# A change to a kernel

A Trainium2 kernel in raw Bass. Each change is traced through the code before it is run; then its result is given, and at the end why.

## The inputs

From the reference program:

~~~python
D_MODEL = 1024
BATCH = 1
SEQ = 512
DEPTH = 2
CHUNK = 64
Q_BLOCK = 128
HEAD_DIM = 64
N_HEADS_DIFF = 4
DIFF_V_DIM = 2 * HEAD_DIM
N_HEADS_SB = 8
N_HEADS_FOX = 8
W_DIFF = N_HEADS_DIFF * DIFF_V_DIM
W_SB = N_HEADS_SB * HEAD_DIM
W_FOX = N_HEADS_FOX * HEAD_DIM
D_MIX = W_DIFF + W_SB + W_FOX
ROT_DIM = HEAD_DIM // 4
ROPE_THETA = 500000.0
NORM_EPS = 1e-6
IN_SPLITS = [W_DIFF, W_DIFF, W_DIFF, W_DIFF,
             W_SB, W_SB, W_SB, W_SB,
             W_FOX, W_FOX, W_FOX, W_FOX,
             N_HEADS_FOX]
D_IN = sum(IN_SPLITS)
GRID_W = 64
CTX_LEN = 256
N_MIXERS = 4
EPS = 1e-6
NEG_INF = -1e30
F32 = jnp.float32
HY_ORDER = 2
HY_SHORT = 3
HY_EMB = 33
HY_FFN = 64
HY_FAST_DECAY = 0.3
HY_SLOW_DECAY = 1.5
HY_TARGET = 1e-2
HY_SHIFT = 0.05
SW_HQ = 16
SW_HKV = 4
SW_REP = SW_HQ // SW_HKV
SW_HD = 64
SW_WINDOW = 128
SW_BLOCK = SW_WINDOW
ROPE_BASE = 10000.0
GD_H = 8
GD_DK = 128
GD_DV = 128
GD_QK = GD_H * GD_DK
GD_V = GD_H * GD_DV
GD_CONV = 3
GD_CHUNK = 64
def setup_inputs(seed=0):
    out = dict(first_inputs(seed))
    for name, value in second_inputs(seed + 1).items():
        if name != "x":
            out[name + "_2"] = value
    return out
def setup_inputs(seed=0):
    import zlib
    import numpy as np
    out = dict(_drawn_inputs(seed))
    spreads = {}
    factors = {'diff_subln': 3.566,
     'ctx_2': 4.753,
     'ada_b_2': 3.944,
     'norm1_w_2': 8.0,
     'norm2_w_2': 39.707,
     'final_norm_w_2': 8.675,
     'hy_b_in_2': 7.938,
     'hy_short_b_2': 7.566,
     'hy_ffn_b1_2': 5.915,
     'hy_ffn_b2_2': 4.331,
     'hy_sin_freq_2': 8.0,
     'hy_b_out_2': 64.0,
     'sw_sink_2': 8.0}
    for name, (base, spread) in spreads.items():
        noise = np.random.default_rng([zlib.crc32(name.encode()), seed]).standard_normal(out[name].shape)
        drawn = base * np.exp(spread * noise) if base else spread * noise
        out[name] = jnp.asarray(drawn.astype(out[name].dtype))
    for name, factor in factors.items():
        out[name] = (out[name] * factor).astype(out[name].dtype)
    return out
~~~

## The kernel

This version passes the check below. Parts that the changes do not touch are left out, as marked.

~~~python
from contextlib import ExitStack
import math
import numpy as np
import concourse.bass as bass
from concourse import mybir
F32 = mybir.dt.float32
BF16 = mybir.dt.bfloat16
ALU = mybir.AluOpType
ACT = mybir.ActivationFunctionType
AX_X = mybir.AxisListType.X
P = 128
D = 1024
KD = D // P
T = 512
TC = 256
DEPTH = 2
# ... lines 17 to 23 left out
WSLOTS = 6
WCH = 2048
LAYER_COLS = {}
GLOBAL_COLS = {}
def _cols(table, spec):
    at = 0
    for name, n in spec:
        table[name] = (at, n)
        at += n
    return at
N_LV = _cols(LAYER_COLS, [("g_pre", KD), ("g_post", KD), ("subln", 1), ("lam_vec", 4), ("f_bias", 1),
                          ("lam_init", 1), ("one_minus", 1), ("ada_b", 48)])
# ... lines 36 to 42 stand in the diff
    i, j = np.arange(P)[:, None], np.arange(P)[None, :]
    m = lambda ok: np.where(ok, 0.0, NEG).astype(np.float32)
    c["masks"] = np.concatenate([m(j // 64 <= i // 64), m(j < i), m(j <= i), m(j >= i)], axis=1)
    inv = np.float32(500000.0) ** (-np.arange(0, 16, 2, dtype=np.float32) / np.float32(16))
    ang = (np.arange(T, dtype=np.float32)[:, None] * inv[None, :]).astype(np.float32)
    cos, sin = np.cos(ang).T, np.sin(ang).T
    rc, rs = np.ones((64, T), np.float32), np.zeros((64, T), np.float32)
# ... lines 50 to 58 left out
    inv = np.float32(10000.0) ** (-np.arange(16, dtype=np.float32) / np.float32(16))
    ang = np.concatenate([row[:, None] * inv, col[:, None] * inv], axis=-1).astype(np.float32)
    cos, sin = np.cos(ang).T, np.sin(ang).T
    perm = np.zeros((64, 64), np.float32)
    for a in range(32):
# ... lines 64 to 84 stand in the diff
        fw_ = (fr * w).astype(np.float32)
# ... lines 86 to 92 stand in the diff
    c["pair"] = pair
    c["iota"] = np.broadcast_to(np.arange(CAP_L, dtype=np.float32), (P, CAP_L)).copy()
    return c
class Map:
    def __init__(self, at=0):
        self.at = at
    def take(self, n):
        a = self.at
        self.at += n
        return a
class Engine:
# ... lines 104 to 106 left out
        self.last = None
        self.phase = 0
        self.loop = None
    def mark(self, sem=None):
        sem = sem or f"{self.name}_step"
        self.counts[sem] = self.counts.get(sem, 0) + 1
        self.last = (self.sems[sem], self.counts[sem])
        return self.sems[sem]
# ... lines 115 to 117 left out
        self.last = None
# ... lines 119 to 122 left out
def end_phase(A):
    if A.last:
        A.e.wait_ge(*A.last)
    A.e.sem_inc(A.sems["arrived"], 1)
    A.e.wait_ge(A.sems["phase_open"], A.opened())
    A.e.sem_inc(A.sems["resumed"], 1)
def open_next_phase(A):
    A.e.wait_ge(A.sems["arrived"], 3)
    first, last = A.sems["_range"]
    A.e.sem_clear(range(first, last + 1))
    A.e.sem_inc(A.sems["phase_open"], 1)
def nth(who, t):
    return sum(1 for x in who[:t + 1] if x == who[t])
PHASE_SEMS = ["arrived", "pe_step", "act_step", "dve_step", "pool_step",
              "const_in", "const2_in", "psum_full", "act_out", "dve_out", "squares", "squares_v", "stat", "rstd", "scaled", "h_ready",
# ... lines 138 to 144 stand in the diff
        S["phase_open"] = ctx.enter_context(nc.semaphore("phase_open"))
        S["resumed"] = ctx.enter_context(nc.semaphore("resumed"))
        for i in range(WSLOTS):
            S[f"w_in{i}"] = ctx.enter_context(nc.semaphore(f"w_in{i}"))
        S["w_used"] = ctx.enter_context(nc.semaphore("w_used"))
# ... lines 150 to 158 left out
        XT_, CT_, HT_, W_ = total.take(KD * T), total.take(KD * TC), total.take(KD * (T + TC)), total.take(WSLOTS * WCH)
        ID_, ON_, GV_, LV_, LS_, MOD_ = (total.take(P), total.take(P), total.take(N_GV), total.take(N_LV),
# ... lines 161 to 167 left out
        ps = ctx.enter_context(nc.psum_tensor("ps", [P, 8, 512], F32))
        def v(at, *dims, p=P, p0=0):
            n = int(np.prod(dims))
            x = M[p0:p0 + p, at:at + n]
            if len(dims) == 2:
                x = x.rearrange("p (a b) -> p a b", b=dims[1])
            if len(dims) == 3:
                x = x.rearrange("p (a b c) -> p a b c", b=dims[1], c=dims[2])
            return x
# ... lines 177 to 182 left out
        IDENT, ONES = v(ID_, P), v(ON_, P)
        MISC = v(MISC_, 96)
# ... lines 185 to 188 left out
        def gv(name, i=0, n=1, p=P):
            at = GV_ + GLOBAL_COLS[name][0] + i
            return M[0:p, at:at + n]
        def lv(name, i=0, n=1, p=P):
            at = LV_ + LAYER_COLS[name][0] + i
            return M[0:p, at:at + n]
        def mod(layer, which, k, side):
            at = MOD_ + layer * 96 + (which * KD + k) * 2 + side
# ... lines 197 to 200 left out
        mm = nc.tensor.matmul
        tr = nc.tensor.transpose
        act = nc.scalar.activation
        tt, ts, stt = nc.vector.tensor_tensor, nc.vector.tensor_scalar, nc.vector.scalar_tensor_tensor
        class Stream:
# ... lines 206 to 219 left out
            def load(self, src):
                s = self.n % WSLOTS
                self.e.wait_ge(S["w_used"], self.number(1))
                self.e.dma_start(v(W_ + s * WCH, WCH), src).then_inc(S[f"w_in{s}"], 16)
                self.n += 1
# ... lines 225 to 241 left out
                self.e.sem_inc(S["w_used"], halves)
                self.n += halves
        N_HYB = 2 * (12 + 12 + 3)
        EB = 8
# ... lines 246 to 310 left out
        SMALL = MISC[:, 32:96]
        HK = [(kind, which, t) for kind in range(3) for which in "qkvg" for t in range(4)]
# ... lines 313 to 466 left out
            mm(ps[:, 7, :], PERM, rope_tile(r), start=True, stop=True).then_inc(A.mark("e_ready"), 1)
# ... lines 468 to 572 left out
                    nc.vector.tensor_copy(QT[:, h, :], ps[:, 6 + hh % 2, :]).then_inc(A.mark("o_out"), 1)
# ... lines 574 to 692 left out
                nc.vector.tensor_copy(YS[:, b, :], ps[:, b, :]).then_inc(A.mark("a_ready"), 1)
# ... lines 694 to 704 left out
        def act_mod_norm(A, n, sq, rs, layer, which, turn, bank=7):
            L, X, H = side(n)
            act_norm(A, X, sq, rs, L, bank, turn)
            for k in range(KD):
                A.e.wait_ge(S["scaled"], (turn - 1) * KD + k + 1)
                act(H[:, k, :], H[:, k, :], ACT.Identity, bias=mod(layer, which, k, n)).then_inc(A.mark("h_ready"), 1)
        def dve_mod_norm(A, n, sq, rs, layer, which, norm, turn):
            L, X, H = side(n)
            sc = v(MOD_ + layer * 96, 48, 2)[:, (which + 1) * KD:(which + 2) * KD, n]
            g = MISC[:, 40:48]
            dve_squares(A, X, sq)
            stt(g, sc, 1.0, gv(norm, layer * KD, KD), ALU.add, ALU.mult).then_inc(A.mark(), 1)
            dve_recip(A, rs, turn)
            for k in range(KD):
# ... lines 719 to 770 stand in the diff
                    A.e.wait_ge(S["dve_out"], j - 1)
                if j == 0:
                    A.e.wait_ge(S["d_ready"], 1)
# ... lines 774 to 787 stand in the diff
                    s = st.get()
                if j >= 4:
                    A.e.wait_ge(S["act_out"], j - 3)
                for k in range(KD):
# ... lines 792 to 795 left out
                    if k == 0 and j % 4 == 0 and j:
                        m.then_inc(S["w_used"], 2)
# ... lines 798 to 821 stand in the diff
                ts(n, n, -MAGIC, None, ALU.add).then_inc(A.mark(), 1)
                A.e.wait_ge(*A.last)
                stt(x, n, -PI2_HI, x, ALU.mult, ALU.add).then_inc(A.mark(), 1)
                A.e.wait_ge(*A.last)
                stt(x, n, -PI2_LO, x, ALU.mult, ALU.add).then_inc(A.mark(), 1)
# ... lines 827 to 832 stand in the diff
                nc.vector.memset(u[:, L + 1:L + 2], 0.0).then_inc(A.mark("d_ready" if u is y.UT[1] else None), 1)
            for j in range(24):
                u, o = y.UT[j % 2], y.U3[:, j, :]
                A.e.wait_ge(S["act_out"], j + 1)
                ts(o, u[:, 1:L + 1], gv("hy_sw", 24 + j), gv("hy_sb", j), ALU.mult, ALU.add).then_inc(A.mark(), 1)
                A.e.wait_ge(*A.last)
# ... lines 839 to 960 stand in the diff
                if b % 4 == 0:
                    s = st.get()
                for k in range(KD):
                    m = mm(ps[:, b, 0:L], Wc[s][:, k, (b % 4) * P:(b % 4 + 1) * P], src[:, k, :],
                           start=(k == 0), stop=(k == KD - 1))
                    if k == 0 and b == 4:
                        m.then_inc(S["w_used"], 2)
                m.then_inc(A.mark("psum_full"), 1)
# ... lines 969 to 972 left out
        def dve_proj_out(A, n, tmp, layer, bias):
            L, X, _ = side(n)
            for b in range(KD):
                A.e.wait_ge(S["psum_full"], b + 1)
                g = mod(layer, 2, b, n)
                if bias:
                    ts(tmp, ps[:, b, 0:L], gv(bias, b), g, ALU.add, ALU.mult).then_inc(A.mark(), 1)
                    A.e.wait_ge(*A.last)
                    tt(X[:, b, :], X[:, b, :], tmp, ALU.add).then_inc(A.mark(), 1)
                    A.e.wait_ge(*A.last)
                else:
                    stt(X[:, b, :], ps[:, b, 0:L], g, X[:, b, :], ALU.mult, ALU.add).then_inc(A.mark(), 1)
            end_phase(A)
# ... lines 986 to 988 left out
        em.at = B_
# ... lines 990 to 1017 left out
        def act_moe_a(A, m_):
# ... lines 1019 to 1026 left out
            for z, n in enumerate(m_.sides):
                L, _, t0 = m_.side(n)[0:3]
                A.e.wait_ge(S["psum_full"], z + 1)
                act(LOGITS[:, t0 * P:t0 * P + L], ps[0:16, 4 + z, 0:L], ACT.Copy).then_inc(A.mark("act_out"), 1)
            for z, n in enumerate(m_.sides):
                L, _, t0 = m_.side(n)[0:3]
# ... lines 1033 to 1039 left out
        def pe_moe_a(A, m_):
            for z, n in enumerate(m_.sides):
                L, _, H = side(n)
                pe_norm(A, SQM(L), L, 7, z + 1)
            A.e.wait_ge(S["const_in"], 32)
            for z, n in enumerate(m_.sides):
                L, _, H = side(n)
# ... lines 1047 to 1051 left out
            for z, n in enumerate(m_.sides):
                L, _, _ = side(n)
# ... lines 1054 to 1218 left out
                nc.vector.tensor_copy(o, i).then_inc(A.mark("dve_out"), 1)
# ... lines 1220 to 1355 left out
                nc.vector.tensor_copy(m_.XS[e % 2], src).then_inc(A.mark("a_ready"), 1)
# ... lines 1357 to 1457 left out
        def pe_sw_a(A, st):
            pe_norm(A, SQW(T), T, 7, 1)
            for j, (w, n, t) in enumerate(SWT):
                L, _, H = side(n)
# ... lines 1462 to 1603 left out
        def dve_sw_c(A):
            def evac_o(gi):
# ... lines 1606 to 1608 left out
                src = ps[h:h + 64, 7, :].rearrange("p (a b q) -> p a b q", a=2, b=2)
# ... lines 1610 to 1649 left out
        def act_final(A):
            act_norm(A, XT, v(AR_, KD, T), v(AR_ + 4096, T), T, 7, 1)
            for k in range(0, KD, 2):
                A.e.wait_ge(S["a_ready"], k + 2)
                A.e.dma_start(out[:, k:k + 2, :], HTL[:, k:k + 2, :]).then_inc(S["stored"], 16)
            A.e.wait_ge(S["stored"], 16 * KD // 2)
        def dve_final(A):
            dve_squares(A, XT, v(AR_, KD, T))
            dve_recip(A, v(AR_ + 4096, T), 1)
# ... lines 1659 to 1665 stand in the diff
        @block.sync
        def _(sp):
# ... lines 1668 to 1676 left out
            with sp.Fori(0, DEPTH) as l:
                st.enter(l, N_HYB)
                wi, wo, wa = (a[n][bass.ds(l, 1)] for n in ("w_in", "w_out", "ada_w_2"))
                for c in range(12):
                    for w in (wi, wa):
                        for half in range(2):
                            st.load(w[:, 2 * c + half].rearrange("o p n -> (o p) n"))
# ... lines 1684 to 1692 stand in the diff
            for c in range(6):
                st.load(a["sw_w_in_2"][c])
# ... lines 1695 to 1698 left out
        def _(e):
            A = Engine(e, "pe", S)
            st = Stream(e)
            e.sem_inc(S["w_used"], WSLOTS)
# ... lines 1703 to 1713 left out
            A.e.wait_ge(S["a_ready"], 2)
# ... lines 1715 to 1722 left out
            A.leave(DEPTH)
            st.leave(DEPTH)
# ... lines 1725 to 1733 stand in the diff
            pe_sw_c(A)
            pe_proj_out(A, st, OS, T)
# ... lines 1736 to 1738 left out
        def _(e):
# ... lines 1740 to 1756 left out
            e.dma_start(CT, a["ctx"]).then_inc(S["const_in"], 16)
            e.wait_ge(S["const_in"], 16)
# ... lines 1759 to 1767 stand in the diff
            act_sw_c(A)
            end_phase(A)
# ... lines 1770 to 1772 left out
        def _(e):
# ... lines 1774 to 1788 left out
                dve_hyb_out(A)
            A.leave(DEPTH)
# ... lines 1791 to 1800 stand in the diff
            dve_proj_out(A, 0, None, 1, None)
            moe(MOES[1])
            dve_final(A)
        @block.gpsimd
        def _(e):
            A = Engine(e, "pool", S)
            open_next_phase(A)
# ... lines 1808 to 1814 stand in the diff
                    open_next_phase(A)
                with e.Fori(0, TURNS) as i:
# ... lines 1817 to 1821 left out
def pack_vectors(inp):
    f = lambda x: np.asarray(x, np.float32)
    col = lambda x: f(x).reshape(-1, P).T
    def short(x):
        x = f(x)
        o = np.zeros((P, x.shape[-1]), np.float32)
        o[:x.shape[0]] = x
        return o
# ... lines 1830 to 1838 left out
        lvs.append(np.concatenate([parts[n] for n in LAYER_COLS], axis=1))
# ... lines 1840 to 1843 left out
    one0 = np.zeros((P, 1), np.float32)
    one0[0] = 1
    dft = lambda L: np.concatenate([np.where(one0 > 0, 1.0, 2.0) / (2 * L), np.full((P, 1), 2.0) / (2 * L)], axis=1)
    g = {
        "c": cc, "pick": pick,
        "norm1": np.concatenate([col(inp["norm1_w_2"][l]) for l in range(2)], axis=1),
        "norm2": np.concatenate([col(inp["norm2_w_2"][l]) for l in range(2)], axis=1),
# ... lines 1851 to 1859 stand in the diff
            np.ascontiguousarray(np.concatenate(lvs, axis=1), dtype=np.float32))
WEIGHTS = ["hy_ffn_w1_2", "hy_ffn_w2_2", "hy_ffn_w3_2", "hy_filter_bias_2", "moe_router_2"]
# ... lines 1862 to 1871 left out
    for at, (x, y, cx, cy) in enumerate(((g, u, 0, 0), (g, u, 1, 1), (d, d, 0, 1))):
        for half in range(2):
# ... lines 1874 to 1877 left out
def prepare(inputs):
    gvec, lvec = pack_vectors(inputs)
    arrays = {n: np.ascontiguousarray(np.asarray(inputs[n])) for n in WEIGHTS}
    f = lambda n: np.asarray(inputs[n], np.float32)
    w_in = f("w_in")
# ... lines 1883 to 1885 left out
    arrays["ada_w_2"] = np.ascontiguousarray(
        f("ada_w_2").reshape(DEPTH, KD, P, 3, WCH).transpose(0, 3, 1, 2, 4).reshape(DEPTH, 3 * KD, P, WCH))
    for n in ("hy_w_in_2", "hy_w_out_2", "sw_w_in_2", "sw_w_out_2"):
# ... lines 1889 to 1894 stand in the diff
    for n, x in shape_constants().items():
        arrays["k_" + n] = np.ascontiguousarray(x)
    return arrays
def kernel(**inputs):
    import concourse.bacc as bacc
    from concourse.bass_utils import run_bass_kernel_spmd
    arrays = prepare(inputs)
# ... lines 1902 to 1908 left out
~~~

## The check

Each version is built for the chip and then run in the instruction-level simulator with its race detector on. The run must end, and the outputs must be finite and agree with the reference within bounds. A version can fail by a data race, a semaphore race, a deadlock, NaN or inf, wrong values, a read of memory that it has not written, or a refusal by the build. The simulator fills memory that was never written with NaN and refuses most reads of bytes that still belong to an earlier tile. The race detector takes semaphore waits and drains, with what follows from them, as order. Queue order serves between TensorE's matmuls and transposes, except in the row-tile case below; on another engine it does not order a compute instruction's write after an earlier compute instruction's read, whatever the distance. It also counts as data races, when nothing orders them, two engines on one PSUM bank and 32-partition quadrant, reads included; two matmuls from different row tiles of one tiling mode into one bank and quadrant; and two Pool instructions in which different Q7 cores both read or both write the same 16 partitions, the cores being counted from each operand's start partition. A wait on an engine's compute instruction covers its earlier compute instructions. Most reads of SBUF or PSUM bytes last written under another tensor's name are refused, padding included.

## Change 1, to the kernel above

~~~diff
--- before.py
+++ after.py
@@ -36,7 +36,7 @@
 N_GV = _cols(GLOBAL_COLS, [("c", 2 * KD), ("pick", 2), ("norm1", 2 * KD), ("norm2", 2 * KD), ("final", KD),
                            ("hy_b_in", 24), ("hy_sw", 72), ("hy_sb", 24), ("hy_b_out", KD),
                            ("ffn_b1", 1), ("ffn_b2", 1), ("freq", 2), ("sink", 16),
-                           ("not0", 1), ("is0", 1), ("dft_l", 2), ("dft_c", 2)])
+                           ("dft_l", 2), ("dft_c", 2)])
 def shape_constants():
     c = {}
     c["ident"] = np.eye(P, dtype=np.float32)
@@ -64,21 +64,19 @@
         perm[a, a + 32] = perm[a + 32, a] = 1
     c["axial"] = np.concatenate([two(np.concatenate([cos, cos])), two(np.concatenate([-sin, sin])), blk(perm)],
                                 axis=1).astype(np.float32)
-    f = np.arange(T)
-    th = 2 * np.pi * ((f[:, None] * f[None, :]) % (2 * T)) / (2 * T)
     tiled = lambda a: a.reshape(-1, P, a.shape[1]).transpose(1, 0, 2).reshape(P, -1)
-    c["dft"] = np.concatenate([tiled(np.cos(th)), tiled(-np.sin(th))], axis=1).astype(np.float32)
     for n, L in (("l", T), ("c", TC)):
-        t = np.arange(L)
-        g = np.arange(P)
-        th = 2 * np.pi * ((t[:, None] * g[None, :]) % (2 * L)) / (2 * L)
-        fw = -np.sin(th)
-        fw[:, 0] = np.where(t % 2, -1.0, 1.0)
-        ny = np.zeros((L, P))
-        ny[:, 0] = 2 * fw[:, 0]
-        c[f"fs0_{n}"] = tiled(fw).astype(np.float32)
-        c[f"gs0_{n}"] = np.ascontiguousarray(fw.T).astype(np.float32)
-        c[f"nyq_{n}"] = tiled(ny).astype(np.float32)
+        half = L // 2
+        even, odd, t, s = 2 * np.arange(half), 2 * np.arange(half) + 1, np.arange(half), np.arange(half + 1)
+        turn = lambda f, x: 2 * np.pi * ((x[:, None] * f[None, :]) % (4 * L)) / (4 * L)
+        fwd = [np.cos(turn(even, 2 * t + 1)), np.cos(turn(odd, 2 * t + 1)),
+               np.sin(turn(even, 2 * t + 1)), np.sin(turn(odd, 2 * t + 1))]
+        fwd[2][:, 0] = np.where(t % 2, -1.0, 1.0)
+        inv = [np.cos(turn(2 * s, even)), np.cos(turn(2 * s, odd)), np.sin(turn(2 * s, even)), np.sin(turn(2 * s, odd))]
+        inv[2][0] = 0.0
+        c[f"fwd_{n}"] = np.concatenate([tiled(x) for x in fwd], axis=1).astype(np.float32)
+        c[f"inv_{n}"] = np.concatenate([tiled(x) for x in inv], axis=1).astype(np.float32)
+        c[f"alt_{n}"] = np.where(s % 2, -1.0, 1.0)[None].astype(np.float32)
         tt = np.linspace(0.0, 1.0, L, dtype=np.float32)[:, None]
         w = (np.float32(2.0 * math.pi) * np.arange(L, dtype=np.float32)[:, None] / np.float32(L)).astype(np.float32)
         fr = np.linspace(1e-4, 15, 16, dtype=np.float32)[None, :]
@@ -86,7 +84,10 @@
         z = np.concatenate([tt, np.cos(fw_), -np.sin(fw_)], axis=-1)
         c[f"pos_{n}"] = np.ascontiguousarray(z.T).astype(np.float32)
         deltas = np.abs(np.linspace(math.log(1e-2) / 1.5, math.log(1e-2) / 0.3, D, dtype=np.float32))
-        c[f"win_{n}"] = (np.exp(-tt * deltas) + np.float32(0.05)).astype(np.float32)
+        win = np.zeros((L + 1, D), np.float32)
+        win[:L] = np.exp(-tt * deltas) + np.float32(0.05)
+        four = np.stack([win[t], win[t + 1], win[L - 1 - t], win[L - t]], axis=1)
+        c[f"win_{n}"] = np.ascontiguousarray(four.reshape(-1, P, 4, 2, 512).transpose(3, 0, 1, 2, 4).reshape(-1, P, WCH))
     pair = np.zeros((P, 2 * CAP_C), np.float32)
     for q in range(4):
         pair[q * CAP_C:(q + 1) * CAP_C, (q // 2) * CAP_C:(q // 2 + 1) * CAP_C] = np.eye(CAP_C)
@@ -138,7 +139,8 @@
               "scores", "maxima", "probs", "weights", "turned", "turned_out", "o_full", "o_out",
               "a_ready", "b_ready", "c_ready", "d_ready", "e_ready", "f_ready", "g_ready",
               "ctx_full", "ctx_out", "ctx_turned", "ctx_silu", "ctx_hidden", "ctx_o_full", "ctx_o_out",
-              "i_ready", "j_ready", "k_ready", "m_ready", "n_ready"]
+              "i_ready", "j_ready", "k_ready", "m_ready", "n_ready",
+              "filter_in", "filter_full", "filter_used", "filter_folded", "data_folded", "product_read", "copied"]
 def build(nc, a, out):
     with ExitStack() as ctx:
         S = {}
@@ -719,52 +721,92 @@
                 stt(H[:, k, :], X[:, k, :], g[:, k:k + 1], rs, ALU.mult, ALU.mult).then_inc(A.mark("scaled"), 1)
             A.e.wait_ge(*A.last)
         ym = Map(AR_)
-        U3_, DC_, DS_ = ym.take(24 * 512), ym.take(2048), ym.take(2048)
-        FS_, GS_, NY_, KS_ = ym.take(512), ym.take(512), ym.take(512), ym.take(4096)
-        WIN_, H2_, T_, W3_, FB_ = ym.take(1024), ym.take(512), ym.take(1024), ym.take(1024), ym.take(512)
+        U3_, FWD_, INV_, ALT_ = ym.take(24 * 512), ym.take(4 * 2 * 256), ym.take(4 * 2 * 257), ym.take(257)
+        KS_, HE_, H2_, HR_ = ym.take(4096), ym.take(4096), ym.take(513), ym.take(513)
+        W3_, FB_ = ym.take(512), ym.take(512)
         assert ym.at <= AR_END, ym.at
-        DC, DS = v(DC_, 4, 512), v(DS_, 4, 512)
         FB = v(FB_, 512, p=1)
-        UT_ = KS_
+        UNITS = [(0, 0), (1, 0), (0, 1), (1, 1)]
+        HEP, HEM, HOM, HOP = 2, 3, 1, 0
+        FILTER_OF = (HEP, HEM, HOM, HOP)
+        DATA_OF = (0, 1, 1, 0)
         class Hy:
             def __init__(s, n):
                 s.n = n
                 s.L = L = (T, TC)[n]
+                s.H = L // 2
                 s.tag = "lc"[n]
-                s.nt = L // P
-                s.step = T // L
+                s.ne = L // P // 2
                 s.U3 = v(U3_, 24, L)
-                s.FS, s.NY = v(FS_, s.nt, P), v(NY_, s.nt, P)
-                s.GS = v(GS_, L)
-                s.UT = [v(UT_ + i * 516, L + 2) for i in range(2)]
-                s.H2 = v(H2_, L, p=64)
-                s.H1 = v(H2_, L, p=64)
-                s.HE, s.HO, s.HB = (v(HT_ + i * 2048, 4, 512) for i in range(3))
+                s.FWD = v(FWD_, 4, s.ne * s.H).rearrange("p a (t f) -> p a t f", f=s.H)
+                s.INV = v(INV_, 4, s.ne * (s.H + 1)).rearrange("p a (f t) -> p a f t", t=s.H + 1)
+                s.ALT = v(ALT_, s.H + 1, p=1)
+                s.HE = v(HE_, 4, s.ne * 512).rearrange("p a (t n) -> p a t n", n=512)
+                s.H2, s.HR = v(H2_, L + 1), v(HR_, L + 1)
+                other = (HT_, HT_ + 2048)[n]
+                s.KS = [v(KS_, 4 * s.ne, 512), v(other, 4 * s.ne, 512)]
+                s.Q_ = (HT_ + KD * T, HT_)[n]
+                s.Q = v(s.Q_, 4, 512)
+                s.FOLD = v(s.Q_, 8, s.H).rearrange("p (a b) t -> p a b t", a=2)
+                s.UT = [v(KS_ + i * 516, L + 2) for i in range(2)]
             def natural(s, c):
-                return v(U3_ + 4 * c * s.L, s.nt, 512)
-            def fwd(s, table, t, f):
-                lo = f * P * s.step
-                return table[:, t, lo:lo + P * s.step:s.step]
-            def inv(s, table, f):
-                return table[:, f, 0:T:s.step]
-        def load_filter_out(e, sem, c, o):
+                return v(U3_ + 4 * c * s.L, 2 * s.ne, 512)
+        HYENAS = [Hy(0), Hy(1)]
+        HY_SLOTS = [12 + 4 * y.ne + 4 for y in HYENAS]
+        def window_slot(e, y, n, j):
+            at = DEPTH * N_HYB + sum(HY_SLOTS[:y.n]) + 12 + n * y.ne + j
+            e.wait_ge(S[f"w_in{at % WSLOTS}"], 16 * (at // WSLOTS + 1))
+            return v(W_ + at % WSLOTS * WCH, 4, 512)
+        def load_filter_out(e, sem, n):
+            c, o = UNITS[n]
             for d in range(2):
                 lo = o * 2048 + d * 1024 + c * 512
-                e.dma_start(v(W3_ + d * 512, 512, p=64), a["hy_ffn_w3_2"][:, lo:lo + 512]).then_inc(sem, 16)
+                e.dma_start(v(W3_, 512, p=64, p0=64 * d), a["hy_ffn_w3_2"][:, lo:lo + 512]).then_inc(sem, 16)
             e.dma_start(FB, a["hy_filter_bias_2"][o:o + 1, c * 512:(c + 1) * 512]).then_inc(sem, 16)
+        def pe_filter(A, y, j, m, bank):
+            r = 64 * (m % 2)
+            lo = j * P
+            h = (y.H2, y.H2, y.HR, y.HR)[m]
+            lo += (0, 1, 1, 0)[m]
+            mm(ps[:, bank, :], h[r:r + 64, lo:lo + P], v(W3_, 512, p=64, p0=r), start=True, stop=True)\
+                .then_inc(A.mark("filter_full"), 1)
+        def dve_filter(A, y, n, j, done, bank, biased=None):
+            w = window_slot(A.e, y, n, j)
+            for m in range(4):
+                A.e.wait_ge(S["filter_full"], done + m + 1)
+                tt(y.HE[:, m, j, :], ps[:, bank + m, :], w[:, m, :], ALU.mult).then_inc(A.mark("filter_used"), 1)
+            if j == 0:
+                A.e.wait_ge(*A.last)
+                tt(y.HE[0:1, 0, 0, :], y.HE[0:1, 0, 0, :], FB, ALU.add).then_inc(A.mark(biased), 1)
+        def dve_filter_fold(A, y, j, half):
+            ra, rb, rc, rd = (y.HE[:, m, j, :] for m in range(4))
+            x0, x1 = y.Q[:, 0, :], y.Q[:, 1, :]
+            A.e.wait_ge(*A.last)
+            if half == 0:
+                tt(x0, ra, rb, ALU.add).then_inc(A.mark(), 1)
+                tt(x1, ra, rb, ALU.subtract).then_inc(A.mark(), 1)
+                A.e.wait_ge(*A.last)
+                tt(ra, rc, rd, ALU.add).then_inc(A.mark(), 1)
+                tt(rb, rc, rd, ALU.subtract).then_inc(A.mark(), 1)
+            else:
+                tt(rc, x0, ra, ALU.add).then_inc(A.mark(), 1)
+                tt(rd, x0, ra, ALU.subtract).then_inc(A.mark(), 1)
+                A.e.wait_ge(*A.last)
+                tt(ra, x1, rb, ALU.add).then_inc(A.mark(), 1)
+                tt(rb, x1, rb, ALU.subtract).then_inc(A.mark("filter_folded"), 1)
         def act_hy_a(A, y):
             e = A.e
             L = y.L
-            pairs = [(v(DC_, 4096), a["k_dft"]), (v(FS_, y.nt * P), a[f"k_fs0_{y.tag}"]),
-                     (v(NY_, y.nt * P), a[f"k_nyq_{y.tag}"]), (v(GS_, L), a[f"k_gs0_{y.tag}"]),
-                     (v(W3_, L, p=33), a[f"k_pos_{y.tag}"]), (v(W3_ + 512, 64, p=33), a["hy_ffn_w1_2"]),
-                     (v(W3_ + 576, 64, p=64), a["hy_ffn_w2_2"])]
+            pairs = [(v(FWD_, 4 * y.ne * y.H), a[f"k_fwd_{y.tag}"]), (v(INV_, 4 * y.ne * (y.H + 1)), a[f"k_inv_{y.tag}"]),
+                     (y.ALT, a[f"k_alt_{y.tag}"]),
+                     (v(HR_, L, p=33), a[f"k_pos_{y.tag}"]), (v(FB_, 64, p=33), a["hy_ffn_w1_2"]),
+                     (v(FB_ + 64, P, p=64), a["hy_ffn_w2_2"])]
             for dst, src in pairs:
                 e.dma_start(dst, src).then_inc(S["const_in"], 16)
-            act_mod_norm(A, y.n, v(KS_, KD, L), v(T_, L), 0, 0, 1)
+            act_mod_norm(A, y.n, v(KS_, KD, L), v(y.Q_, L), 0, 0, 1)
             for r in range(2):
                 A.e.wait_ge(S["b_ready"], r + 1)
-                act(y.H2, v(T_, L, p=64), ACT.Sin).then_inc(A.mark("c_ready"), 1)
+                act(v(H2_, L, p=(64, P)[r]), v(y.Q_, L, p=(64, P)[r]), ACT.Sin).then_inc(A.mark("c_ready"), 1)
             for j in range(24):
                 A.e.wait_ge(S["psum_full"], j + 1)
                 if j >= 2:
@@ -774,14 +816,14 @@
                 act(y.UT[j % 2][:, 1:L + 1], ps[:, j % 4, 0:L], ACT.Identity, bias=gv("hy_b_in", j)).then_inc(A.mark("act_out"), 1)
                 if j == 3:
                     A.e.wait_ge(S["e_ready"], 2)
-                    load_filter_out(e, S["const_in"], 0, 0)
-            A.e.wait_ge(S["const_in"], 16 * 10)
+                    load_filter_out(e, S["const_in"], 0)
+            A.e.wait_ge(S["const_in"], 16 * 9)
             end_phase(A)
         def pe_hy_a(A, y, st):
             L = y.L
             pe_norm(A, v(KS_, KD, L), L, 7, 1)
-            A.e.wait_ge(S["const_in"], 16 * 7)
-            mm(ps[0:64, 6, 0:L], v(W3_ + 512, 64, p=33), v(W3_, L, p=33), start=True, stop=True).then_inc(A.mark("e_ready"), 1)
+            A.e.wait_ge(S["const_in"], 16 * 6)
+            mm(ps[0:64, 6, 0:L], v(FB_, 64, p=33), v(HR_, L, p=33), start=True, stop=True).then_inc(A.mark("e_ready"), 1)
             _, _, H = side(y.n)
             for j in range(24):
                 if j % 4 == 0:
@@ -798,24 +840,35 @@
                 m.then_inc(A.mark("psum_full"), 1)
                 if j == 1:
                     A.e.wait_ge(S["c_ready"], 1)
-                    mm(ps[0:64, 5, 0:L], v(W3_ + 576, 64, p=64), y.H1, start=True, stop=True).then_inc(A.mark("e_ready"), 1)
+                    mm(ps[:, 5, 0:L], v(FB_ + 64, P, p=64), v(H2_, L, p=64), start=True, stop=True).then_inc(A.mark("e_ready"), 1)
+                for t in range(y.ne):
+                    if j == FILTER_AT[t]:
+                        if t == 0:
+                            A.e.wait_ge(S["const_in"], 16 * 9)
+                            A.e.wait_ge(S["i_ready"], 1)
+                        for m in range(4):
+                            if t:
+                                A.e.wait_ge(S["filter_used"], m + 1)
+                            pe_filter(A, y, t, m, 4 + m)
                 if j == 23:
                     st.done(A)
                 elif j % 4 == 3:
                     st.next()
             end_phase(A)
+        FILTER_AT = (17, 19)
         MAGIC = 1.5 * 2.0 ** 23
         PI2_HI = 6.28125
         PI2_LO = TWO_PI - PI2_HI
         PI_IN = 3.1415925
         def dve_hy_a(A, y):
             L = y.L
-            dve_mod_norm(A, y.n, v(KS_, KD, L), v(T_, L), 0, 0, "norm1", 1)
-            x, n = v(T_, L, p=64), v(T_ + 512, L, p=64)
+            dve_mod_norm(A, y.n, v(KS_, KD, L), v(y.Q_, L), 0, 0, "norm1", 1)
             for r in range(2):
                 A.e.wait_ge(S["e_ready"], r + 1)
-                src = ps[0:64, 6 - r, 0:L]
-                ts(x, src, gv("ffn_b1" if r == 0 else "ffn_b2", p=64), gv("freq", r, p=64), ALU.add, ALU.mult).then_inc(A.mark(), 1)
+                rows = (64, P)[r]
+                x, n = v(y.Q_, L, p=rows), v(y.Q_ + 512, L, p=rows)
+                src = ps[0:rows, 6 - r, 0:L]
+                ts(x, src, gv("ffn_b1" if r == 0 else "ffn_b2", p=rows), gv("freq", r, p=rows), ALU.add, ALU.mult).then_inc(A.mark(), 1)
                 A.e.wait_ge(*A.last)
                 ts(n, x, 1 / TWO_PI, MAGIC, ALU.mult, ALU.add).then_inc(A.mark(), 1)
                 A.e.wait_ge(*A.last)
@@ -827,6 +880,9 @@
                 A.e.wait_ge(*A.last)
                 ts(x, x, PI_IN, -PI_IN, ALU.min, ALU.max).then_inc(A.mark("b_ready"), 1)
                 A.e.wait_ge(S["c_ready"], r + 1)
+            nc.vector.memset(y.H2[:, L:L + 1], 0.0).then_inc(A.mark(), 1)
+            A.e.wait_ge(*A.last)
+            nc.vector.tensor_copy(y.HR, y.H2[:, ::-1]).then_inc(A.mark("i_ready"), 1)
             A.e.wait_ge(S["stat"], 1)
             for u in y.UT:
                 nc.vector.memset(u[:, 0:1], 0.0).then_inc(A.mark(), 1)
@@ -839,122 +895,180 @@
                 stt(o, u[:, 0:L], gv("hy_sw", j), o, ALU.mult, ALU.add).then_inc(A.mark(), 1)
                 A.e.wait_ge(*A.last)
                 stt(o, u[:, 2:L + 2], gv("hy_sw", 48 + j), o, ALU.mult, ALU.add).then_inc(A.mark("dve_out"), 1)
-            end_phase(A)
-        def act_hy_b(A, y, c, o):
-            e = A.e
-            for t in range(y.nt):
-                if t >= 2:
-                    A.e.wait_ge(S["dve_out"], t - 1)
-                e.dma_start(v(WIN_ + (t % 2) * 512, 512),
-                            a[f"k_win_{y.tag}"][t * P:(t + 1) * P, c * 512:(c + 1) * 512])\
-                    .then_inc(S[("m_ready", "n_ready")[t % 2]], 16)
-            A.e.wait_ge(S["turned"], y.nt)
-            for t in range(y.nt):
-                act(y.natural(c)[:, t, :], ps[:, t, :], ACT.Copy).then_inc(A.mark("turned_out"), 1)
-            if (c, o) != (1, 1):
-                A.e.wait_ge(S["dve_out"], y.nt)
-                load_filter_out(e, S["i_ready"], c + o, 1 - o)
-            for f in range(2 * y.nt):
-                A.e.wait_ge(S["psum_full"], f + 1)
-                act(v(KS_, 8, 512)[:, f, :], ps[:, f % 4, :], ACT.Copy,
-                           scale=gv("dft_" + y.tag, 0 if f % y.nt == 0 else 1)).then_inc(A.mark("act_out"), 1)
-            if (c, o) != (1, 1):
-                A.e.wait_ge(S["i_ready"], 48)
-            end_phase(A)
-        def pe_hy_b(A, y, c, o):
-            nt = y.nt
-            for t in range(nt):
-                if t >= 2:
-                    A.e.wait_ge(S["dve_out"], t - 1)
-                for d in range(2):
-                    m = mm(ps[:, 4 + 2 * (t % 2) + d, :], y.H2[:, t * P:(t + 1) * P], v(W3_ + d * 512, 512, p=64),
-                           start=True, stop=True)
-                m.then_inc(A.mark("a_ready"), 1)
-                if t == 1:
-                    for tn in range(nt):
-                        for b in range(4):
-                            m = tr(ps[:, tn, b * P:(b + 1) * P], y.U3[:, c * 4 + b, tn * P:(tn + 1) * P], IDENT)
-                        m.then_inc(A.mark("turned"), 1)
-            A.e.wait_ge(S["dve_out"], nt)
-            for g in range(2 * nt):
-                f = g % nt
-                if g == 0:
-                    A.e.wait_ge(S["turned_out"], nt)
-                if g >= 4:
-                    A.e.wait_ge(S["act_out"], g - 3)
-                for t in range(nt):
-                    if g < nt:
-                        m = mm(ps[:, g % 4, :], y.fwd(DC, t, f), y.HE[:, t, :], start=(t == 0), stop=(t == nt - 1))
-                    elif f:
-                        m = mm(ps[:, g % 4, :], y.fwd(DS, t, f), y.HO[:, t, :], start=(t == 0), stop=(t == nt - 1))
+                for t in range(y.ne):
+                    if j == FILTER_AT[t] + 1:
+                        dve_filter(A, y, 0, t, 4 * t, 4)
+                        dve_filter_fold(A, y, t, 0)
+                        dve_filter_fold(A, y, t, 1)
+            end_phase(A)
+        LAST = len(UNITS) - 1
+        def pe_hy_b(A, y, st):
+            ne = y.ne
+            def spectrum(n):
+                A.e.wait_ge(S["filter_folded"], ne * n)
+                A.e.sem_inc(S["w_used"], ne)
+                st.n += ne
+                if n:
+                    A.e.wait_ge(S["turned_out"], 2 * ne * n)
+                for i in range(4 * ne):
+                    kind, g = i // ne, i % ne
+                    if i >= 4:
+                        A.e.wait_ge(S["act_out"], 4 * ne * n + i - 3)
+                    for t in range(ne):
+                        m = mm(ps[:, i % 4, :], y.FWD[:, kind, t, g * P:(g + 1) * P], y.HE[:, FILTER_OF[kind], t, :],
+                               start=(t == 0), stop=(t == ne - 1))
+                    m.then_inc(A.mark("psum_full"), 1)
+            def filters(n):
+                A.e.wait_ge(S["filter_in"], 48 * n)
+                A.e.wait_ge(S["act_out"], 4 * ne * n)
+                for j in range(ne):
+                    for m in range(4):
+                        if j:
+                            A.e.wait_ge(S["filter_used"], 4 * (ne * (n - 1) + j - 1) + m + 1)
+                        pe_filter(A, y, j, m, m)
+            def turn(n):
+                A.e.wait_ge(S["data_folded"], n + 1)
+                if n < LAST:
+                    A.e.wait_ge(S["filter_used"], 4 * ne * (n + 1))
+                else:
+                    A.e.wait_ge(S["act_out"], 4 * ne * (n + 1))
+                for j in range(2 * ne):
+                    for b in range(4):
+                        m = tr(ps[:, j, b * P:(b + 1) * P], y.FOLD[:, j // ne, b, j % ne * P:(j % ne + 1) * P], IDENT)
+                    m.then_inc(A.mark("turned"), 1)
+            def data(n):
+                c, o = UNITS[n]
+                A.e.wait_ge(S["turned_out"], 2 * ne * (n + 1))
+                if n:
+                    A.e.wait_ge(S["o_out"], 4 * n)
+                for i in range(2 * ne):
+                    if i >= 2:
+                        A.e.wait_ge(S["product_read"], 2 * ne * n + i - 1)
+                    for part in range(2):
+                        kind = 2 * part + i // ne
+                        g = i % ne
+                        for t in range(ne):
+                            m = mm(ps[:, 4 + 2 * (i % 2) + part, :], y.FWD[:, kind, t, g * P:(g + 1) * P],
+                                   y.natural(c)[:, DATA_OF[kind] * ne + t, :], start=(t == 0), stop=(t == ne - 1))
+                    m.then_inc(A.mark("c_ready"), 1)
+            def inverse(n):
+                KS = y.KS[n % 2]
+                for b in range(4):
+                    bank = 4 + 2 * (b % 2)
+                    cols = slice(b * P, (b + 1) * P)
+                    sums = [ps[:, bank, 0:y.H + 1], ps[:, bank + 1, 0:y.H + 1]]
+                    if b >= 2:
+                        A.e.wait_ge(S["o_out"], 4 * n + b - 1)
+                    for i in range(2 * ne):
+                        if b == 0:
+                            A.e.wait_ge(S["d_ready"], 2 * ne * n + i + 1)
+                        kind, g = i // ne, i % ne
+                        mm(sums[kind], KS[:, i, cols], y.INV[:, kind, g, :], start=(i == 0), stop=(i == 2 * ne - 1))
+                        m = mm(sums[1 - kind], KS[:, 2 * ne + i, cols], y.INV[:, 2 + kind, g, :],
+                               start=(i == 0), stop=(i == 2 * ne - 1))
+                        if i == 0:
+                            mm(sums[0], KS[0:1, 2 * ne, cols], y.ALT, start=False, stop=False)
+                    m.then_inc(A.mark("o_full"), 1)
+            for n in range(-1, LAST + 1):
+                if n >= 0:
+                    data(n)
+                if n < LAST:
+                    spectrum(n + 1)
+                if n + 2 <= LAST:
+                    filters(n + 2)
+                if n < LAST:
+                    turn(n + 1)
+                if n >= 0:
+                    inverse(n)
+            end_phase(A)
+        def act_hy_b(A, y):
+            ne = y.ne
+            load_filter_out(A.e, S["filter_in"], 1)
+            for n in range(-1, LAST + 1):
+                if n < LAST:
+                    KS = y.KS[(n + 1) % 2]
+                    if n >= 1:
+                        A.e.wait_ge(S["o_full"], 4 * n)
+                    for i in range(4 * ne):
+                        A.e.wait_ge(S["psum_full"], 4 * ne * (n + 1) + i + 1)
+                        act(KS[:, i, :], ps[:, i % 4, :], ACT.Copy,
+                            scale=gv("dft_" + y.tag, 0 if i in (0, 2 * ne) else 1)).then_inc(A.mark("act_out"), 1)
+                    if n + 3 <= LAST:
+                        A.e.wait_ge(S["filter_full"], 4 * ne * (n + 2))
+                        A.e.wait_ge(S["b_ready"], n + 2)
+                        load_filter_out(A.e, S["filter_in"], n + 3)
+                    c = UNITS[n + 1][0]
+                    for j in range(2 * ne):
+                        A.e.wait_ge(S["turned"], 2 * ne * (n + 1) + j + 1)
+                        act(y.natural(c)[:, j, :], ps[:, j, :], ACT.Copy).then_inc(A.mark("turned_out"), 1)
+                if n >= 0:
+                    for b in range(4):
+                        A.e.wait_ge(S["o_full"], 4 * n + b + 1)
+                        if b >= 2:
+                            A.e.wait_ge(S["o_out"], 4 * n + b - 1)
+                        act(y.Q[:, 2 + b % 2, 0:y.H + 1], ps[:, 5 + 2 * (b % 2), 0:y.H + 1], ACT.Copy)\
+                            .then_inc(A.mark("copied"), 1)
+            end_phase(A)
+        def dve_hy_b(A, y):
+            ne, L, H = y.ne, y.L, y.H
+            def products(n):
+                KS = y.KS[n % 2]
+                q = [y.Q[:, i, :] for i in range(4)]
+                A.e.wait_ge(S["act_out"], 4 * ne * (n + 1))
+                for i in range(2 * ne):
+                    A.e.wait_ge(S["c_ready"], 2 * ne * n + i + 1)
+                    bank = 4 + 2 * (i % 2)
+                    ur, ui = ps[:, bank, :], ps[:, bank + 1, :]
+                    kr, ki = KS[:, i, :], KS[:, 2 * ne + i, :]
+                    tt(q[0], ur, kr, ALU.mult).then_inc(A.mark(), 1)
+                    tt(q[1], ui, ki, ALU.mult).then_inc(A.mark(), 1)
+                    tt(q[2], ur, ki, ALU.mult).then_inc(A.mark(), 1)
+                    tt(q[3], ui, kr, ALU.mult).then_inc(A.mark("product_read"), 1)
+                    A.e.wait_ge(*A.last)
+                    tt(kr, q[0], q[1], ALU.subtract).then_inc(A.mark(), 1)
+                    if i == 0:
+                        tt(ki, q[2], q[3], ALU.add).then_inc(A.mark(), 1)
+                        A.e.wait_ge(*A.last)
+                        nc.vector.tensor_copy(kr[0:1], q[0][0:1]).then_inc(A.mark(), 1)
+                        ts(ki[0:1], q[1][0:1], -1.0, None, ALU.mult).then_inc(A.mark("d_ready"), 1)
                     else:
-                        mm(ps[:, g % 4, :], y.FS[:, t, :], y.HO[:, t, :], start=(t == 0), stop=False)
-                        m = mm(ps[:, g % 4, :], y.NY[:, t, :], y.HB[:, t, :], start=False, stop=(t == nt - 1))
-                m.then_inc(A.mark("psum_full"), 1)
-            A.e.wait_ge(S["act_out"], 2 * nt)
-            for f in range(nt):
-                if f >= 2:
-                    A.e.wait_ge(S["b_ready"], f - 1)
-                for part in range(2):
-                    for t in range(nt):
-                        w = y.fwd(DC, t, f) if part == 0 else y.fwd(DS, t, f) if f else y.FS[:, t, :]
-                        m = mm(ps[:, 2 * (f % 2) + part, :], w, y.natural(c)[:, t, :], start=(t == 0), stop=(t == nt - 1))
-                m.then_inc(A.mark("c_ready"), 1)
-            A.e.wait_ge(S["d_ready"], nt)
-            for b in range(4):
-                for f in range(2 * nt):
-                    rhs = y.inv(DC, f) if f < nt else y.GS if f == nt else y.inv(DS, f - nt)
-                    m = mm(ps[:, 4 + b, 0:y.L], v(KS_, 8, 512)[:, f, b * P:(b + 1) * P], rhs,
-                           start=(f == 0), stop=(f == 2 * nt - 1))
-                m.then_inc(A.mark("o_full"), 1)
-            end_phase(A)
-        def dve_hy_b(A, y, c, o):
-            nt = y.nt
-            KS = v(KS_, 8, 512)
-            t0, t1 = v(T_, 512), v(T_ + 512, 512)
-            for t in range(nt):
-                w = v(WIN_ + (t % 2) * 512, 512)
-                A.e.wait_ge(S["a_ready"], t + 1)
-                A.e.wait_ge(S[("m_ready", "n_ready")[t % 2]], 16 * (t // 2 + 1))
-                fw, bw = ps[:, 4 + 2 * (t % 2), :], ps[:, 5 + 2 * (t % 2), :]
-                hb = y.HB[:, t, :]
-                tt(t0, fw, w, ALU.mult).then_inc(A.mark(), 1)
-                if t == 0:
-                    stt(hb, bw, gv("not0"), w, ALU.mult, ALU.mult).then_inc(A.mark(), 1)
+                        tt(ki, q[2], q[3], ALU.add).then_inc(A.mark("d_ready"), 1)
                     A.e.wait_ge(*A.last)
-                    tt(t0[0:1], t0[0:1], FB, ALU.add).then_inc(A.mark(), 1)
-                else:
-                    tt(hb, bw, w, ALU.mult).then_inc(A.mark(), 1)
-                A.e.wait_ge(*A.last)
-                tt(y.HE[:, t, :], t0, hb, ALU.add).then_inc(A.mark(), 1)
-                tt(y.HO[:, t, :], t0, hb, ALU.subtract).then_inc(A.mark("dve_out"), 1)
-                A.e.wait_ge(*A.last)
-            krp, kip = y.HO[:, 0, :], y.HO[:, 1, :]
-            A.e.wait_ge(S["act_out"], nt + 1)
-            A.e.wait_ge(S["psum_full"], 2 * nt)
-            ts(kip, KS[:, nt, :], gv("not0"), None, ALU.mult).then_inc(A.mark(), 1)
-            ts(krp, KS[:, 0, :], gv("not0"), None, ALU.mult).then_inc(A.mark(), 1)
-            A.e.wait_ge(*A.last)
-            stt(krp, KS[:, nt, :], gv("is0"), krp, ALU.mult, ALU.add).then_inc(A.mark(), 1)
-            A.e.wait_ge(*A.last)
-            q = [t0, t1, v(WIN_, 512), v(WIN_ + 512, 512)]
-            A.e.wait_ge(S["act_out"], 2 * nt)
-            for f in range(nt):
-                A.e.wait_ge(S["c_ready"], f + 1)
-                ur, ui = ps[:, 2 * (f % 2), :], ps[:, 2 * (f % 2) + 1, :]
-                kr, ki = KS[:, f, :], KS[:, nt + f, :]
-                kr_i, ki_ = (krp, kip) if f == 0 else (kr, ki)
-                tt(q[0], ur, kr, ALU.mult).then_inc(A.mark(), 1)
-                tt(q[1], ui, ki_, ALU.mult).then_inc(A.mark(), 1)
-                tt(q[2], ur, ki_, ALU.mult).then_inc(A.mark(), 1)
-                tt(q[3], ui, kr_i, ALU.mult).then_inc(A.mark("b_ready"), 1)
-                A.e.wait_ge(*A.last)
-                tt(kr, q[0], q[1], ALU.subtract).then_inc(A.mark(), 1)
-                tt(ki, q[2], q[3], ALU.add).then_inc(A.mark("d_ready"), 1)
-                A.e.wait_ge(*A.last)
-            for b in range(4):
-                A.e.wait_ge(S["o_full"], b + 1)
-                tt(y.U3[:, c * 4 + b, :], ps[:, 4 + b, 0:y.L], y.U3[:, 8 * (o + 1) + c * 4 + b, :], ALU.mult).then_inc(A.mark(), 1)
+            def fold(n):
+                c = UNITS[n][0]
+                for b in range(4):
+                    u = y.U3[:, 4 * c + b, :]
+                    tt(y.FOLD[:, 0, b, :], u[:, 0:H], u[:, H:L][:, ::-1], ALU.add).then_inc(A.mark(), 1)
+                    tt(y.FOLD[:, 1, b, :], u[:, 0:H], u[:, H:L][:, ::-1], ALU.subtract)\
+                        .then_inc(A.mark("data_folded" if b == 3 else None), 1)
+            def filters(n):
+                A.e.wait_ge(S["psum_full"], 4 * ne * n)
+                for j in range(ne):
+                    dve_filter(A, y, n, j, 4 * (ne * (n - 1) + j), 0, "b_ready")
+            def gate(n, b):
+                c, o = UNITS[n]
+                z = y.U3[:, 4 * c + b, :]
+                pa, pb = ps[:, 4 + 2 * (b % 2), 0:H + 1], y.Q[:, 2 + b % 2, 0:H + 1]
+                A.e.wait_ge(S["copied"], 4 * n + b + 1)
+                tt(z[:, 0:H], pa[:, 1:H + 1], pb[:, 1:H + 1], ALU.add).then_inc(A.mark(), 1)
+                tt(z[:, H:L][:, ::-1], pa[:, 0:H], pb[:, 0:H], ALU.subtract).then_inc(A.mark("o_out"), 1)
+                A.e.wait_ge(*A.last)
+                tt(z, z, y.U3[:, 8 * (o + 1) + 4 * c + b, :], ALU.mult).then_inc(A.mark(), 1)
+            for n in range(-1, LAST + 1):
+                if n >= 0:
+                    products(n)
+                if n < LAST:
+                    fold(n + 1)
+                if n + 2 <= LAST:
+                    filters(n + 2)
+                if n < 0:
+                    A.e.wait_ge(S["turned"], 2 * ne)
+                for b in range(4):
+                    if n >= 0:
+                        gate(n, b)
+                    if n + 2 <= LAST and b < 2 * ne:
+                        dve_filter_fold(A, y, b // 2, b % 2)
+                A.e.wait_ge(*A.last)
             end_phase(A)
         def pe_proj_out(A, st, src, L):
             for b in range(KD):
@@ -1659,7 +1773,6 @@
             for k in range(KD):
                 stt(HTL[:, k, :], XT[:, k, :], gv("final", k), v(AR_ + 4096, T), ALU.mult, ALU.mult)\
                     .then_inc(A.mark("a_ready"), 1)
-        HYENAS = [Hy(0), Hy(1)]
         MOES = [Moe(0), Moe(1)]
         H_PHASES = 3
         TURNS = N_EXP // EB
@@ -1684,9 +1797,12 @@
                 for c in range(6):
                     st.load(wo[:, c].rearrange("o p n -> (o p) n"))
             st.leave(DEPTH)
-            for _y in HYENAS:
+            for y in HYENAS:
                 for c in range(12):
                     st.load(a["hy_w_in_2"][c])
+                for c, _o in UNITS:
+                    for j in range(y.ne):
+                        st.load(a[f"k_win_{y.tag}"][c * y.ne + j])
                 for c in range(4):
                     st.load(a["hy_w_out_2"][c])
             experts(0)
@@ -1725,9 +1841,7 @@
             end_phase(A)
             for y in HYENAS:
                 pe_hy_a(A, y, st)
-                for c in range(2):
-                    for o in range(2):
-                        pe_hy_b(A, y, c, o)
+                pe_hy_b(A, y, st)
                 pe_proj_out(A, st, y.U3, y.L)
             moe(MOES[0])
             pe_sw_a(A, st)
@@ -1759,9 +1873,7 @@
             end_phase(A)
             for y in HYENAS:
                 act_hy_a(A, y)
-                for c in range(2):
-                    for o in range(2):
-                        act_hy_b(A, y, c, o)
+                act_hy_b(A, y)
                 end_phase(A)
             moe(MOES[0])
             act_sw_a(A)
@@ -1791,10 +1903,8 @@
             end_phase(A)
             for y in HYENAS:
                 dve_hy_a(A, y)
-                for c in range(2):
-                    for o in range(2):
-                        dve_hy_b(A, y, c, o)
-                dve_proj_out(A, y.n, v(T_, y.L), 0, "hy_b_out")
+                dve_hy_b(A, y)
+                dve_proj_out(A, y.n, v(y.Q_, y.L), 0, "hy_b_out")
             moe(MOES[0])
             dve_sw_a(A)
             dve_sw_c(A)
@@ -1808,7 +1918,7 @@
             with e.Fori(0, DEPTH) as l:
                 for _p in range(H_PHASES):
                     open_next_phase(A)
-            for _p in range(1 + 2 * (1 + 4 + 1)):
+            for _p in range(1 + 2 * 3):
                 open_next_phase(A)
             for layer in range(2):
                 for _p in range(3):
@@ -1851,9 +1961,9 @@
         "final": col(inp["final_norm_w_2"]), "hy_b_in": col(inp["hy_b_in_2"]),
         "hy_sw": np.concatenate([col(inp["hy_short_w_2"][i]) for i in range(3)], axis=1),
         "hy_sb": col(inp["hy_short_b_2"]), "hy_b_out": col(inp["hy_b_out_2"]),
-        "ffn_b1": short(f(inp["hy_ffn_b1_2"])[:, None]), "ffn_b2": short(f(inp["hy_ffn_b2_2"])[:, None]),
-        "freq": short(f(inp["hy_sin_freq_2"]).T), "sink": np.broadcast_to(f(inp["sw_sink_2"])[None], (P, 16)),
-        "not0": 1 - one0, "is0": one0, "dft_l": dft(T), "dft_c": dft(TC),
+        "ffn_b1": short(f(inp["hy_ffn_b1_2"])[:, None]), "ffn_b2": short(np.tile(f(inp["hy_ffn_b2_2"]), 2)[:, None]),
+        "freq": short(np.tile(f(inp["hy_sin_freq_2"]).T, (2, 1))), "sink": np.broadcast_to(f(inp["sw_sink_2"])[None], (P, 16)),
+        "dft_l": dft(T), "dft_c": dft(TC),
     }
     gvec = np.concatenate([g[n] for n in GLOBAL_COLS], axis=1)
     return (np.ascontiguousarray(gvec, dtype=np.float32),
@@ -1889,6 +1999,7 @@
         arrays[n] = column_slots(f(n))
     arrays["moe_w"] = np.stack([expert_slots(f("moe_w_gate_2")[l], f("moe_w_up_2")[l], f("moe_w_down_2")[l])
                                 for l in range(DEPTH)])
+    arrays["hy_ffn_w2_2"] = np.tile(f("hy_ffn_w2_2"), (1, 2))
     arrays["x"] = transposed(inputs["x"][0])
     arrays["ctx"] = transposed(inputs["ctx_2"][0])
     arrays["k_gvec"], arrays["k_lvec"] = gvec, lvec
~~~

### Trace

1. Hunks in order.
   - `GLOBAL_COLS` drops `not0` and `is0`. Constants become `fwd_*`, `inv_*`, `alt_*` and a four-way windowed `win_*`. Seven phase semaphores are added.
   - The `ym` map is rebuilt: `HE_`, `HR_`, `FWD_`, `INV_`, `ALT_`. `KS[1]` and `Q` move into `HT_`.
   - New helpers are `window_slot`, `pe_filter`, `dve_filter` and `dve_filter_fold`.
   - The hy_a functions compute the first filter in banks 4-7. The hy_b functions become one phase over four `UNITS`, pipelined.
   - The sync engine streams window tiles through the `W_` ring. The phase count becomes `1 + 2 * 3`. Host packing tiles `ffn_b2`, `freq` and `w2` to 128 rows.

2. Phase and load counts. Per hyena the phases are hy_a, hy_b and proj_out, three, matching `1 + 2 * 3`. `const_in` takes 6 loads, then 3 from `load_filter_out`. The latter are issued only after `e_ready` 2, which itself follows PE's wait for 96, so neither 96 nor 144 can be met by the wrong increments. `FB_` first holds `w1` and `w2`. Both matmuls have finished by `e_ready` 2, so overwriting is ordered.

3. Space. Old `ym` is 26112 words. The new sum is 12288 + 2048 + 2056 + 257 + 4096 + 4096 + 513 + 513 + 512 + 512 = 26891. Growth is 779 words, 3116 bytes a partition. `AR_END` is in left-out lines, so the assert cannot be settled here.

4. Window ring. `N_HYB` is 54, so hyena 0 starts at slot 108 and its first window is slot 120: ring slot 0, wait 16*21 = 336. Can it deadlock at j = 18? Window index 12 needs 7 freed slots and index 13 needs 8. PE frees 2 each at j = 4, 8, 12, 16, which makes 8 before the filters at j = 17 and 19. Window indices 14 to 17 need j = 20 or `st.done`. No cycle is visible; the `Stream` internals are left out. `spectrum(n)` returns `ne` slots after `filter_folded` reaches `ne * n`, past DVE's window reads.

5. Filter matmuls in hy_a. Banks 4+m use rows 0 or 64. Bank 5 earlier took the second FFN product on row tile 0, and m = 1 writes it from row tile 64. Does queue order have to serve across row tiles? It does not have to: `e_ready`, DVE, `c_ready`, then `A.e.wait_ge(S["i_ready"], 1)` order it. For t = 1, `filter_used` m+1 precedes each reuse.

6. H2 and HR. The r = 1 Sin writes all 128 rows of L columns. The memset fills column L, a wait follows, then the reversed copy writes `HR`, overwriting the position table after `e_ready` 1 has been consumed. All 513 columns are written before PE reads them.

7. The fold, for j = 0, with `ra` to `rd` being `HE[:, 0..3, 0, :]` and `x0`, `x1` in `Q`.
   - `dve_filter` writes the four parts, then the bias row after a wait. The fold opens with `A.e.wait_ge(*A.last)`.
   - Half 0 reads `ra`, `rb` into `x0`, `x1`, waits, then writes `ra = rc + rd` and `rb = rc - rd`. That pair only shares reads.
   - Half 1 opens with a wait, then writes `rc = x0 + ra` and `rd = x0 - ra`. Their former readers are covered by the opening wait. Another wait follows.
   - Then come `tt(ra, x1, rb, ALU.add).then_inc(A.mark(), 1)` and, directly behind it, `tt(rb, x1, rb, ALU.subtract).then_inc(A.mark("filter_folded"), 1)`.
   - Is the write of `rb` ordered after the first instruction's read of `rb`? The first reads all 512 columns of `HE[:, 1, 0, :]` on 128 partitions, and the second overwrites the same bytes. Nothing stands between them but Vector queue order. The stated check does not accept queue order on that engine for a write after an earlier read. The second instruction's own read of `rb` is in place and is not the issue; its neighbour's read is.
   - The Trainium skill's Vector engine page says the drain between operations is a start-to-start gap and not a data-visibility fence, which gives no ordering here. No explicit drain is printed.
   - The pair is reached at DVE j = 18 of the first hyena, j = 20 for t = 1, and again in every unit of hy_b.

8. Hy_b buffers. `FOLD` covers all 2048 words of `Q` for hyena 0. `products` ends each trip with a wait before `fold` writes. ACT's `copied` writes to `Q[2..3]` follow its waits for every `turned`. The filter fold's writes to `Q[0..1]` follow `turned`, or `copied` behind it. `gate` overwrites `natural(c)` only after `o_full`, which is behind all of `data(n)`. Those places hold.

9. PSUM in hy_b. `spectrum` waits `act_out` for bank reuse and `turned_out` for `2 * ne * n`. `turn` waits `filter_used`. `data` waits `o_out` 4n, and `inverse` with b = 2 waits 4n + 1. ACT reads bank 5 or 7, and DVE waits `copied` before reading 4 or 6.

10. Arithmetic. Half-sample phases give even cosine on the sum and odd cosine on the difference, with sine the reverse, as `DATA_OF = (0, 1, 1, 0)` says. The fold leaves HOP, HOM, HEP, HEM in slots 0 to 3, matching the constants. Nyquist sits in sine row 0: `-q[1]` goes through `ALT`, and `inv[2][0] = 0.0` removes it from the ordinary sum. Values look right.

11. Weighing. The one firm fault is the unordered overwrite of `rb` behind the preceding read on the Vector engine, present on every schedule and met in the first hyena's first phase. The unseen `AR_END` assert is only a possibility. Numerics would probably agree, so the forecast is a reported data race on `HE[:, 1, j, :]`.

Verdict before the run: it fails with a data race (chance of passing: 10 in 100).

### Result

The version failed with a data race.

~~~text
PsumBankConflict: PSUM bank conflict (core 0): DVE READ(ps) and the earlier PE WRITE(ps) both use PSUM bank 4, partitions 0-31, and nothing orders them: the earlier instruction is PE instruction #2780 and engine DVE is only synchronized with PE instructions through #2772.
Prior Instruction I-4421 :  PE Matmult wait:S[d_ready]>=14 out=[dt.float32@ps_set+2048:[[4096, 128], [1, 257]]] in=[dt.float32@mem_set+40459:[[53150, 128], [1, 257]], dt.float32@mem_set+6656:[[53150, 128], [1, 128]]] start_tensor_calc=False stop_tensor_calc=False tile_size=(128, 128) tile_position=(0, 0) 
Current Instruction I-12839 : DVE TensorTensor wait:S[c_ready]>=15 out=[dt.float32@mem_set+10240:[[53150, 128], [1, 512]]] in=[dt.float32@ps_set+2048:[[4096, 128], [1, 512]], dt.float32@mem_set+7168:[[53150, 128], [1, 512]]] op=AluOpType.mult  update:S[dve_step]++1
~~~

## Trying a fix

DVE's bank 4 read waits for `c_ready` 15: `products(3)`, i = 2 in the first hyena, where ne = 2. The PE writer waits for `d_ready` 14: `inverse(3)`, b = 0, i = 1. For n < LAST, `turn(n + 1)` waits for `data_folded`, behind all of `products(n)`. At n = 3 no turn follows, so the change's b = 0 loop enters banks 4 and 5 after `d_ready` 13, while trip 2's spectrum there is unread. Step 9 checks only b = 2. The inverse must wait for the last product reading that pair: `product_read` 2 * ne * (n + 1) - 1, here 15. Trip 3 uses banks 6 and 7, which b = 1 enters after `d_ready` 16. Step 7's unordered overwrite of `rb` is the other printed unguarded reuse; it gets a wait too.

~~~diff
--- before.py
+++ after.py
@@ -794,4 +794,5 @@
                 A.e.wait_ge(*A.last)
                 tt(ra, x1, rb, ALU.add).then_inc(A.mark(), 1)
+                A.e.wait_ge(*A.last)
                 tt(rb, x1, rb, ALU.subtract).then_inc(A.mark("filter_folded"), 1)
         def act_hy_a(A, y):
@@ -960,4 +961,6 @@
                     if b >= 2:
                         A.e.wait_ge(S["o_out"], 4 * n + b - 1)
+                    if b == 0:
+                        A.e.wait_ge(S["product_read"], 2 * ne * (n + 1) - 1)
                     for i in range(2 * ne):
                         if b == 0:
~~~

Count 15 comes after all four reads of trip 2, so banks 4 and 5 are free. All of `data(n)` is issued before the wait, so it cannot deadlock. In the second hyena ne = 1 and the count is already implied by the first `d_ready`. The fold's wait names its preceding instruction. No space or semaphore total changes. The remaining risk is a fault in the second hyena, the output projection or the numerics, which this run never reached. Chance of passing: 82 in 100.

The patched version passed the check.

The run passes with both waits, so the bank 4 and 5 collision is cured; the patched version was not run on a chip. The new count gives up the overlap of `inverse(3)`, b = 0, with product 2 in the first hyena; elsewhere earlier waits imply it. No run tested the `rb` wait alone, and no message named that pair, so the pass does not show that the wait was needed.

## Why change 1 failed

The check counts two engines on one PSUM bank and quadrant as a race, and the Trainium skill's PSUM page says the hardware raises a collision error for it. Before the change, `pe_hy_b` put the data in banks 0 to 3 and the inverse in banks 4 to 7, behind `A.e.wait_ge(S["d_ready"], nt)`. On a chip, an unread data spectrum could be overwritten, or that error raised (not run).

The trace in hindsight. The outcome was reached by a wrong cause. Step 7 decided it, on the `rb` overwrite. The failing run had passed that pair in hy_a and in the folds of units 1 to 3 when it stopped, and its message names another pair. The patch added a wait there, but the failing run, which had none, shows that the check did not report that pair.

Step 11 is false: "The one firm fault is the unordered overwrite of `rb`". The reported fault lies in hy_b, not in "the first hyena's first phase".

Step 9 is false: "DVE waits `copied` before reading 4 or 6". That holds for `gate`, but `products` reads them after its `act_out` and `c_ready` waits, with no wait for `copied`. For `inverse` the step gave b = 2 and never b = 0.

Two small slips changed nothing: step 1 says `w2` is tiled to 128 rows, but `np.tile(f("hy_ffn_w2_2"), (1, 2))` doubles its columns, and step 7 says "every unit of hy_b", but hy_b folds the filters of units 1 to 3 only.

Step 3's sums recount to 26891 and 779. The `AR_END` doubt and step 4's `Stream` internals rested on left-out lines; the version built and ran, which settles the assert, and the patched version ran to its end without a deadlock.

To carry over. When pipelined stages on TensorE share PSUM banks, check each stage's first write against the last reader of that bank, above all in the final trip, where the intervening stages that carried the ordering are skipped.
